# A change to a kernel

A Trainium2 kernel in raw Bass. Each change is traced through the code before it is run; then its result is given, and at the end why.

## The inputs

From the reference program:

~~~python
D_MODEL = 1024
BATCH = 1
SEQ = 256
DEPTH = 1
CHUNK = 64
Q_BLOCK = 128
MEM_LEN = 256
EPS = 1e-6
MLA_HEADS = 4
MLA_Q_RANK = 256
MLA_KV_RANK = 128
MLA_NOPE = 64
MLA_ROPE = 32
MLA_V = 128
ROPE_THETA = 10000.0
FOX_HEADS = 4
FOX_DIM = 64
CHK_HEADS = 4
CHK_DIM = 64
CHK_LEFT = 8
BAND = (CHK_LEFT + 1) * CHUNK
REL_MAX = 128
REL_SIZE = (CHUNK - 1) + REL_MAX + 1
A_WIDTH = MLA_HEADS * MLA_V
B_WIDTH = FOX_HEADS * FOX_DIM
C_WIDTH = CHK_HEADS * CHK_DIM
MIX_WIDTH = A_WIDTH + B_WIDTH + C_WIDTH
IN_SIZES = (MLA_Q_RANK, MLA_KV_RANK, MLA_ROPE,
            B_WIDTH, B_WIDTH, B_WIDTH, FOX_HEADS,
            C_WIDTH, C_WIDTH, C_WIDTH)
IN_WIDTH = sum(IN_SIZES)
IN_SPLIT_POINTS = tuple(int(v) for v in np.cumsum(IN_SIZES)[:-1])
CROSS_HEADS = 4
CROSS_DIM = 128
CROSS_WIDTH = CROSS_HEADS * CROSS_DIM
FFN_HIDDEN = ((-(-(8 * D_MODEL) // 3) + 255) // 256) * 256
DEPTH_2 = 2
N_EVEN = (DEPTH_2 + 1) // 2
N_ODD = DEPTH_2 // 2
GM_GROUPS = 4
GM_CH = D_MODEL // 8
def setup_inputs(seed=0):
    out = dict(first_inputs(seed))
    for name, value in second_inputs(seed + 1).items():
        if name != "x":
            out[name + "_2"] = value
    return out
def setup_inputs(seed=0):
    import zlib
    import numpy as np
    out = dict(_drawn_inputs(seed))
    spreads = {}
    factors = {'norm_cross': 8.0,
     'norm_mem': 6.01,
     'norm_mix_2': 5.898,
     'norm_ffn_2': 38.6,
     'ev_g_v_2': 41.723,
     'ev_b_s_2': 30.842,
     'ev_pool_scale_2': 22.169,
     'od_lam_q1_2': 64.0,
     'od_lam_k1_2': 64.0,
     'od_lam_q2_2': 131.375,
     'od_lam_k2_2': 7.397,
     'od_g_sub_2': 200.0,
     'final_norm_2': 22.5,
     'norm_ffn': 5.046}
    for name, (base, spread) in spreads.items():
        noise = np.random.default_rng([zlib.crc32(name.encode()), seed]).standard_normal(out[name].shape)
        drawn = base * np.exp(spread * noise) if base else spread * noise
        out[name] = jnp.asarray(drawn.astype(out[name].dtype))
    for name, factor in factors.items():
        out[name] = (out[name] * factor).astype(out[name].dtype)
    return out
~~~

## The kernel

This version passes the check below. Parts that the changes do not touch are left out, as marked.

~~~python
from contextlib import ExitStack
import numpy as np
import concourse.bass as bass
from concourse import mybir
P = 128
D = 1024
KT = D // P
T = 256
NB = T // P
EPS = 1e-6
NEG = -1e30
MLA_H, NOPE, ROPE, MLA_V = 4, 64, 32, 128
QK = NOPE + ROPE
FFN = 2816
FT = FFN // P
HEADS8, TOPK, NKEYS = 8, 16, 128
SETS = 2 * HEADS8
TILES = NKEYS
SUB = 2.0 ** -40
SUB_MAX = 2.0 ** 26
SUM_MAX = 3.4028234663852886e38 * SUB * SUB
LAM_INIT = 0.8 - 0.6 * float(np.exp(-0.3))
WINDOWS = (2, 4, 8, 16)
F32 = mybir.dt.float32
I32 = mybir.dt.int32
U32 = mybir.dt.uint32
F32R = mybir.dt.float32r
ALU = mybir.AluOpType
ACT = mybir.ActivationFunctionType
AX = mybir.AxisListType.X
SLOTS = 3
SLOT = 4096
E_SLOTS = 3
STEP = 6
CANDS = 16 + 7 * 8 + 8
GROUP = 4
P_SLOTS = 4
CHOICE_TILES, GATE_TILES = 20, 12
EARLY = CHOICE_TILES + GATE_TILES
LATE = TILES - EARLY
COLS = {}
_at = 0
for _name, _n in (("norm_mix", 8), ("q_norm", 2), ("kv_norm", 1), ("out_norm", 8), ("norm_cross", 8),
                  ("norm_mem", 8), ("norm_ffn", 8), ("final_norm", 8), ("c", 8), ("ada_b", 96),
                  ("norm_mix_2", 16), ("norm_ffn_2", 16), ("g_v", 4), ("pool_scale", 4), ("b_s", 4),
                  ("g_sub", 1), ("final_norm_2", 8), ("f_bias", 4)):
    COLS[_name] = (_at, _n)
    _at += _n
NCOLS = _at
def _plan():
    ada = [("ada", l, j) for l in range(2) for j in range(12)]
    order = [("win", i) for i in range(5)] + [("mla",), ("ck",), ("cv",)]
    for name in [("wo", 0), ("wo", 1), ("wcq",), ("wco",)] + [("gu", i) for i in range(FT // 2)] + [("down", i) for i in range(6)]:
        order += [name, ada.pop(0)]
    for name in [("ev", 0), ("ev", 1), ("ev", 2)]:
        order += [name, ada.pop(0)]
    order += [("evs",), ("evo", 0), ("evo", 1)] + [("pq", 0, i) for i in range(4)]
    order += [("od", i) for i in range(6)] + [("odo", 0), ("odo", 1)] + [("pq", 1, i) for i in range(4)]
    return order
STREAM = _plan()
WIN = (0, 416, 928, 1188, 1700, 1956)
IN_PARTS = [("od", i) for i in range(1, 6)]
SIZE = {("mla",): 2 * 384 + 768, ("evs",): 1024, ("down", 5): 2048}
SIZE |= {("win", i): KT * (WIN[i + 1] - WIN[i]) for i in range(5)}
def gate_steps(g):
    every = range(GATE_TILES * KT * g // (T // GROUP), GATE_TILES * KT * (g + 1) // (T // GROUP))
    return [(CHOICE_TILES + n, [s % KT for s in every if s // KT == n]) for n in sorted({s // KT for s in every})]
VALUES = [*range(CHOICE_TILES, EARLY), *range(CHOICE_TILES), *range(EARLY, TILES)]
def program(nc, d, out):
    ctx = ExitStack()
    with ctx:
        def sb(name, n, dt=F32):
            return ctx.enter_context(nc.sbuf_tensor(name, [P, n], dt))
        sems = {}
        def sem(name):
            if name not in sems:
                sems[name] = ctx.enter_context(nc.semaphore(name))
            return sems[name]
        shared = (("HN", NB * D), ("HT", KT * T), ("ring", SLOTS * SLOT),
                  ("arena", T * NKEYS))
        with ExitStack() as whole_floats:
            hn_flat, ht_flat, ring, arena = [whole_floats.enter_context(nc.sbuf_tensor(name, [P, n], F32))[:, :] for name, n in shared]
        hn_r, ht_r, ring_r = [sb(f"{name}_rounded", n, F32R)[:, :] for name, n in shared[:3]]
        parts_at = 13600
        sb("arena_before", parts_at)
        parts_r = sb("parts", 3 * SLOT, F32R)[:, :]
        sb("arena_behind", T * NKEYS - parts_at - 3 * SLOT)
        HN = hn_flat.rearrange("p (b n) -> p b n", b=NB)
        HT = ht_flat.rearrange("p (k t) -> p k t", k=KT)
        X = sb("X", NB * D)[:, :].rearrange("p (b n) -> p b n", b=NB)
        cols = sb("cols", NCOLS)
        ident = sb("ident", P)[:, :]
        iota = sb("iota", P)[:, :]
        MOD = sb("MOD", 96)
# ... lines 95 to 99 left out
        ps = ctx.enter_context(nc.psum_tensor("ps", [P, 8, 512], F32))
        def col(name, i=0, n=None):
            a, w = COLS[name]
            return cols[:, a + i:a + i + (w if n is None else n)]
        class Region:
            def __init__(self, at=0):
                self.at = at
            def take(self, n, dt=None):
                a = arena[:, self.at:self.at + n]
                self.at += n
                assert self.at <= T * NKEYS, self.at
                return a if dt is None else a.bitcast(dt)
        def r3(a, n):
            return a.rearrange("p (a b) -> p a b", a=n)
# ... lines 114 to 183 left out
        ch = Region()
        early = r3(ch.take(CHOICE_TILES * T), CHOICE_TILES)
        early_t = early.rearrange("p i t -> p t i")
        pq_t = r3(ch.take(SETS * T), SETS)
# ... lines 188 to 204 left out
        assert max(two.at, three.at, ch.at) <= keys_at
        gates = arena[:, CHOICE_TILES * T:].rearrange("p (t i) -> p t i", i=TILES - CHOICE_TILES)
        ones = sb("ones", P)[:, :]
        eps = small[:, 0:1]
# ... lines 209 to 219 left out
        def norm(src, dst, segs, junk=None):
            return dict(src=src, dst=dst, segs=segs, junk=junk or dst)
        whole = [(0, D)]
        NORMS = {
# ... lines 224 to 239 left out
        for k, (name, n) in enumerate(NORMS.items()):
            n["no"], n["col"] = k, at
            at += 2 * len(n["segs"])
        assert at <= 76, at
        ss, rms, rstd = stat[:, 0:76], stat[:, 76:152], stat[:, 152:228]
        def widths(segs):
            groups = []
            for i, (lo, hi) in enumerate(segs):
                if groups and groups[-1][2] == hi - lo:
                    groups[-1][1] += 1
                else:
                    groups.append([i, i + 1, hi - lo])
            return groups
        PAIRED = (0, 2, 1, 3)
# ... lines 254 to 294 left out
        ATT = {"self": [unit_of(k, b) for k in ("mla", "fox", "chk") for b in range(NB)],
# ... lines 296 to 304 left out
        tile_no = {}
        chunk_no = {name: i for i, name in enumerate(STREAM)}
        released = {}
        def weights(name):
            s = chunk_no[name] % SLOTS
            return ring[:, s * SLOT:s * SLOT + SIZE.get(name, SLOT)]
        def weights_low(name):
            s = chunk_no[name] % SLOTS
            return ring_r[:, s * SLOT:(s + 1) * SLOT]
        def weights_high(name):
            return w_high[:, split_no[name] % 2]
        def wait_weights(eng, name):
            i = chunk_no[name]
            eng.wait_ge(sem(f"arrived{i % SLOTS}"), 16 * (i // SLOTS + 1))
        def tile(name):
            return ps[:, tile_no[name] % 8, :]
        def wait_tile(eng, name):
            i = tile_no[name]
            eng.wait_ge(sem(f"filled{i % 8}"), i // 8 + 1)
            return tile(name)
        def drained(ins, name):
            ins.then_inc(sem(f"drained{tile_no[name] % 8}"), 1)
# ... lines 327 to 331 left out
        exp_vh = r3(ring_r[:, 8 * D:10 * D], 2)
        meanwhile = r3(ring[:, 0:3 * D], GATE_TILES)
        pre_u = r3(ring[:, 6 * D:10 * D], P_SLOTS)
        ht_high = r3(ring_r[:, 10 * D:12 * D], KT)
        ht_low = r3(ht_r, KT)
# ... lines 337 to 341 left out
        NG = T // GROUP
        block = ctx.enter_context(nc.Block())
        @block.tensor
        def _(pe):
            def claim(name):
                i = len(tile_no)
                tile_no[name] = i
                if i >= 8:
                    pe.wait_ge(sem(f"drained{i % 8}"), i // 8)
                return ps[:, i % 8, :]
            def publish(ins, name):
                ins.then_inc(sem(f"filled{tile_no[name] % 8}"), 1)
                return sem(f"filled{tile_no[name] % 8}"), tile_no[name] // 8 + 1
            def in_parts(out_, w, x, first, last):
                for i, (p, q) in enumerate(((w[0], x[0]), (w[0], x[1]), (w[1], x[0]))):
                    mm = pe.matmul(out_, p, q, start=(first and i == 0), stop=(last and i == 2))
                return mm
            def parts(name):
                pe.wait_ge(sem("ht_parts"), 1)
                pe.wait_ge(sem("weights_low"), split_no[name] + 1)
                return r3(weights_high(name), KT), r3(weights_low(name), KT)
            def rows_in_parts(name):
                w = parts(name)
                for b in range(NB):
                    t = claim((name, b))
                    for k in range(KT):
                        mm = in_parts(t, [h[:, k, b * P:(b + 1) * P] for h in ht_parts], [p[:, k, :] for p in w], k == 0, k == KT - 1)
                    released[name] = publish(mm, (name, b))
            def rows(chunk, name, src, w, n, nk=KT):
                for b in range(NB):
                    t = claim((name, b))
                    for k in range(nk):
                        mm = pe.matmul(t[:, 0:n], src[:, k, b * P:(b + 1) * P], w[:, k, :],
                                       start=(k == 0), stop=(k == nk - 1))
                    released[chunk] = publish(mm, (name, b))
            def turned(chunk, name, src, w, n):
                for i in range(n // 256):
                    t = claim((name, i))
                    for j in range(2):
                        for k in range(KT):
                            mm = pe.matmul(t[:, j * T:(j + 1) * T], w[:, k, i * 256 + j * P:i * 256 + (j + 1) * P],
                                           src[:, k, :], start=(k == 0), stop=(k == KT - 1))
                    released[chunk] = publish(mm, (name, i))
            def turn(norm, nk=KT):
                n = NORMS[norm]
                for b in range(NB):
                    pe.wait_ge(sem("normed"), NB * n["no"] + b + 1)
                    for i in range(0, nk, 4):
                        t = claim((norm, b, i))
                        for k in range(i, min(i + 4, nk)):
                            mm = pe.transpose(t[:, (k - i) * P:(k - i + 1) * P], n["dst"](b)[:, k * P:(k + 1) * P], ident)
                        publish(mm, (norm, b, i))
            def turn_heads(name, src, width, heads):
                for b in range(NB):
                    for i in range(0, heads, 4):
                        t = claim((name, b, i))
                        for h in range(i, i + 4):
                            mm = pe.transpose(t[0:width, (h - i) * P:(h - i + 1) * P],
                                              src[:, b, h * width:(h + 1) * width], ident)
                        publish(mm, (name, b, i))
            def scores(u):
                for half in range(2):
                    t = claim(("s", u["no"], half))
                    for m in range(2):
                        pairs = u["qk"][2 * half + m]
                        for i, (q, k) in enumerate(pairs):
                            mm = pe.matmul(t[:, m * T:(m + 1) * T], q, k, start=(i == 0), stop=(i == len(pairs) - 1))
                    publish(mm, ("s", u["no"], half))
            def turn_probs(u):
                pe.wait_ge(sem("probs"), u["no"] + 1)
                for half in range(2):
                    t = claim(("pt", u["no"], half))
                    for m in range(2):
                        for kb in range(NB):
                            mm = pe.transpose(t[:, (2 * m + kb) * P:(2 * m + kb + 1) * P],
                                              u["p"][:, 2 * half + m, kb * P:(kb + 1) * P], ident)
                    publish(mm, ("pt", u["no"], half))
            def values(u):
                pe.wait_ge(sem("probs_turned"), u["no"] + 1)
                t = claim(("o", u["no"]))
                for m in range(4):
                    for kb in range(NB):
                        mm = pe.matmul(t[:, m * u["dv"]:(m + 1) * u["dv"]], u["pt"][:, m, kb, :], u["v"](kb, m),
                                       start=(kb == 0), stop=(kb == NB - 1))
                publish(mm, ("o", u["no"]))
            def attention(units):
                scores(units[0])
                scores(units[1])
                for i, u in enumerate(units):
                    turn_probs(u)
                    if i + 2 < len(units):
                        scores(units[i + 2])
                    values(u)
            def fold(l, j):
                i = 12 * l + j
                pe.wait_ge(sem("ada_summed"), i + 1)
                t = claim(("ada", l, j))
                for c in range(4):
                    mm = pe.matmul(t[:, c:c + 1], acc_ada[:, i % 4, c * P:(c + 1) * P], ones[:, 0:1], start=True, stop=True)
                publish(mm, ("ada", l, j))
            ada_left = [(l, j) for l in range(2) for j in range(12)]
            def next_fold():
                fold(*ada_left.pop(0))
            def spread(name, diag, n=8):
                pe.wait_ge(sem("diag"), SPREADS[name] + 1)
                for i in range(0, n, 4):
                    t = claim(("spread", name, i))
                    for k in range(i, i + 4):
                        mm = pe.matmul(t[:, (k - i) * P:(k - i + 1) * P], ones, diag[:, k * P:(k + 1) * P], start=True, stop=True)
                    publish(mm, ("spread", name, i))
# ... lines 452 to 468 left out
            for half in range(2):
                for b in range(NB):
                    t = claim(("mkv", half, b))
                    mm = pe.matmul(t[:, 0:384], lat_t[:, 2, b * P:(b + 1) * P], w[:, 768 + half * 384:768 + (half + 1) * 384],
                                   start=True, stop=True)
                    released[("mla",)] = publish(mm, ("mkv", half, b))
            pe.wait_ge(sem("h_ready"), H_READY["mem"])
            wait_weights(pe, ("ck",))
# ... lines 477 to 507 left out
            for b in range(NB):
                for half in range(2):
                    t = claim(("wco", b, half))
                    for k in range(4):
                        mm = pe.matmul(t, cross_t[:, k, b * P:(b + 1) * P], w[:, k, half * 512:(half + 1) * 512],
                                       start=(k == 0), stop=(k == 3))
                    released[("wco",)] = publish(mm, ("wco", b, half))
            turn("ffn")
            pe.wait_ge(sem("h_ready"), H_READY["ffn"])
            for i in range(FT // 2):
                name = ("gu", i)
                wait_weights(pe, name)
                turned(name, name, HT, r3(weights(name), KT), 512)
                next_fold()
            pe.wait_ge(sem("act_ready"), FT // 2)
            down = [claim(("down", b, half)) for b in range(NB) for half in range(2)]
            for c in range(6):
                name = ("down", c)
                wait_weights(pe, name)
                nk = 4 if c < 5 else 2
                w = r3(weights(name), nk)
                for k in range(nk):
                    kt = 4 * c + k
                    for b in range(NB):
                        for half in range(2):
                            mm = pe.matmul(down[2 * b + half], act_t[:, kt, b * P:(b + 1) * P], w[:, k, half * 512:(half + 1) * 512],
                                           start=(kt == 0), stop=(kt == FT - 1))
                            if kt == FT - 1:
                                released[name] = publish(mm, ("down", b, half))
                if c < 5:
                    mm.then_inc(sem("down_read"), 1)
                    released[name] = (sem("down_read"), c + 1)
                if c < 4:
                    next_fold()
            for _ in range(2):
                next_fold()
            spread("end1", diag_f)
            def experts(l):
                turn(f"peer_{l}")
                pe.wait_ge(sem("h_ready"), H_READY[f"peer_{l}"])
                for i in range(4):
                    name = ("pq", l, i)
                    wait_weights(pe, name)
                    for j in range(2):
                        h = 2 * i + j
                        turned(name, (name, j), HT, r3(weights(name), KT)[:, :, j * 256:(j + 1) * 256], 256)
                        pe.wait_ge(sem("keys_loaded"), 16 * (l + 1))
                        pe.wait_ge(sem("stored"), STORED[f"pq_{l}_{h}"])
                        t = claim((f"sc_{l}", h))
                        for s in range(2):
                            for b in range(NB):
                                mm = pe.matmul(t[:, (2 * s + b) * P:(2 * s + b + 1) * P], pq_t[:, 2 * h + s, b * P:(b + 1) * P],
                                               keys_t[:, 2 * h + s, :], start=True, stop=True)
                        publish(mm, (f"sc_{l}", h))
                for bank in range(8):
                    pe.wait_ge(sem(f"drained{bank}"), (len(tile_no) - 1 - bank) // 8 + 1)
                def early_scores(n, steps):
                    if 0 in steps:
                        pe.wait_ge(sem(f"early_u{n % P_SLOTS}_arrived"), 16 * (l * EARLY // P_SLOTS + n // P_SLOTS + 1))
                        if n >= 2:
                            pe.wait_ge(sem("early_kept"), l * EARLY + n - 1)
                    for k in steps:
                        mm = pe.matmul(ps[:, 4 + n % 2, 0:T], pre_u[:, n % P_SLOTS, k * P:(k + 1) * P], HT[:, k, :],
                                       start=(k == 0), stop=(k == KT - 1))
                    if KT - 1 in steps:
                        mm.then_inc(sem("expert_scored"), 1)
                for n in range(CHOICE_TILES):
                    early_scores(n, range(KT))
                pe.wait_ge(sem("chosen"), l + 1)
                for b in range(NB):
                    t = claim((f"slots_{l}", b))
                    for a in range(3):
                        mm = pe.transpose(t[:, a * P:(a + 1) * P], chosen[:, a, b, :], ident)
                    publish(mm, (f"slots_{l}", b))
                for bank in range(8):
                    pe.wait_ge(sem(f"drained{bank}"), (len(tile_no) - 1 - bank) // 8 + 1)
                def gate_products(g):
                    u = g % 2
                    pe.wait_ge(sem("hot"), l * NG + g + 1)
                    if g >= 2:
                        pe.wait_ge(sem("gates_kept"), l * NG + g - 1)
                    for t in range(GROUP):
                        mm = pe.matmul(ps[:, 6 + u, t * P:(t + 1) * P], hot[:, u, 1, t, :], hot[:, u, 0, t, :],
                                       start=True, stop=True)
                    mm.then_inc(sem("gates_made"), 1)
                for g in range(NG):
                    gate_products(g)
                    for n, steps in gate_steps(g):
                        early_scores(n, steps)
                pe.wait_ge(sem("early_kept"), (l + 1) * EARLY)
                spread(f"g2_{l}", hn_flat)
                pe.wait_ge(sem("g2_row"), l + 1)
                for bank in range(8):
                    pe.wait_ge(sem(f"drained{bank}"), (len(tile_no) - 1 - bank) // 8 + 1)
                def expert_scores(j, ready):
                    pe.wait_ge(sem("expert_u"), ready)
                    for k in range(KT):
                        c = slice(k * P, (k + 1) * P)
                        mm = in_parts(ps[:, 4 + j % 2, 0:T], (exp_uh[:, j % 2, c], exp_ul[:, j % E_SLOTS, c]),
                                           (ht_high[:, k, :], ht_low[:, k, :]), k == 0, k == KT - 1)
                    mm.then_inc(sem("expert_scored"), 1)
                def expert_values(j, ready, first=False, last=False):
                    pe.wait_ge(sem("expert_gated"), ready)
                    pe.wait_ge(sem("expert_v"), ready)
                    for b in range(NB):
                        for half in range(2):
                            t, c = slice(b * P, (b + 1) * P), slice(half * 512, (half + 1) * 512)
                            mm = in_parts(ps[:, 2 * b + half, :], (act_h[:, j % 2, t], act_l[:, j % 2, t]),
                                               (exp_vh[:, j % 2, c], exp_vl[:, j % E_SLOTS, c]), first, last)
                    mm.then_inc(sem("expert_used"), 1)
                base = l * TILES
                pe.wait_ge(sem("ht_split"), l + 1)
                pe.sem_inc(sem("expert_used"), 1)
                for n in range(EARLY - 1):
                    expert_values(n, base + n + 1, first=(n == 0))
                expert_scores(EARLY, l * LATE + 1)
                expert_values(EARLY - 1, base + EARLY)
                turns = (LATE - 2) // STEP
                with pe.Fori(0, turns) as i:
                    for j in range(STEP):
                        n = EARLY + j
                        expert_scores(n + 1, i * STEP + (l * LATE + j + 2))
                        expert_values(n, i * STEP + (base + n + 1))
                for n in range(EARLY + turns * STEP, TILES):
                    if n + 1 < TILES:
                        expert_scores(n + 1, l * LATE + n + 2 - EARLY)
                    expert_values(n, base + n + 1, last=(n == TILES - 1))
            turn("mix_0")
            pe.wait_ge(sem("h_ready"), H_READY["mix_0"])
            wait_weights(pe, ("ev", 0))
# ... lines 638 to 664 left out
            for b in range(NB):
                t = claim(("spatial", b))
                for g in range(4):
                    mm = pe.matmul(t[:, g * P:(g + 1) * P], vn[:, b, g * P:(g + 1) * P], ws_m[:, g, :], start=True, stop=True)
                released[("evs",)] = publish(mm, ("spatial", b))
            pe.wait_ge(sem("h_ready"), H_READY["even_y"])
            spread("g1_0", hn_flat)
# ... lines 672 to 696 left out
        def _(act):
            own = [0]
            def step(ins):
                own[0] += 1
                ins.then_inc(sem("act_steps"), 1)
            def settle():
                act.wait_ge(sem("act_steps"), own[0])
            def root(name, x=None):
                n = NORMS[name]
                ns = len(n["segs"])
                for b in range(NB):
                    if x is not None:
# ... lines 709 to 720 left out
            def store(dst, name, func=ACT.Copy, src=None):
                t = wait_tile(act, name)
                ins = act.activation(dst, t if src is None else src(t), func)
                drained(ins, name)
            def stored(name):
                last = name_of_last[0]
                i = tile_no[last]
                act.wait_ge(sem(f"drained{i % 8}"), i // 8 + 1)
                act.sem_inc(sem("stored"), 1)
            name_of_last = [None]
            def put(dst, name, func=ACT.Copy, src=None):
                store(dst, name, func, src)
                name_of_last[0] = name
            def high_part(name):
                n = split_no[name]
                wait_weights(act, name)
                if n >= 2:
                    s, v = released[IN_PARTS[n - 2]]
                    act.wait_ge(s, v)
                act.activation(weights_high(name), weights(name), ACT.Copy).then_inc(sem("weights_high"), 1)
            def soft(u):
                k = u["no"] % 3
                act.wait_ge(sem("maxima"), u["no"] + 1)
                for m in range(4):
                    ins = act.activation(u["p"][:, m, :], u["s"][:, m, :], ACT.Exp, bias=mx[:, k, m:m + 1], accum_out=sums[:, k, m:m + 1])
                ins.then_inc(sem("probs"), 1)
            def put_probs(u):
                for half in range(2):
                    put(u["pt"][:, 2 * half:2 * half + 2].rearrange("p m a q -> p (m a q)"), ("pt", u["no"], half))
                i = tile_no[("pt", u["no"], 1)]
                act.wait_ge(sem(f"drained{i % 8}"), i // 8 + 1)
                act.sem_inc(sem("probs_turned"), 1)
            def attention(units):
                soft(units[0])
                for i, u in enumerate(units):
                    if i + 1 < len(units):
                        soft(units[i + 1])
                    put_probs(u)
# ... lines 759 to 783 left out
                for b in range(NB):
                    put(mkv[:, b, half * 384:(half + 1) * 384], ("mkv", half, b), src=lambda t: t[:, 0:384])
            stored("mla")
            for i in range(2):
                put(cross_k[:, 2 * i:2 * i + 2].rearrange("p a t -> p (a t)"), ("ck", i))
            act.wait_ge(sem("forget_in"), 1)
            step(act.activation(fz[:, 2], fz[:, 1], ACT.Exp))
            settle()
            act.activation(fz[:, 3], fz[:, 2], ACT.Ln, bias=unit).then_inc(sem("forget_ln"), 1)
            for name, dst in (("mq_t", mq_t), ("mk_t", mk_t)):
                for b in range(NB):
                    put(dst[0:QK, :, b * P:(b + 1) * P], (name, b, 0), src=lambda t: r3(t[0:QK, :], 4))
                    i = tile_no[(name, b, 0)]
                    act.wait_ge(sem(f"drained{i % 8}"), i // 8 + 1)
                    act.sem_inc(sem("heads_turned"), 1)
            for b in range(NB):
                put(cross_v[:, b, :], ("cv", b))
            stored("cv")
            attention(ATT["self"])
            act.wait_ge(sem("y_ready"), 1)
            root("y")
            root("cross", "wo")
            for i in range(2):
                put(cross_q[:, 2 * i:2 * i + 2].rearrange("p a t -> p (a t)"), ("wcq", i))
            stored("wcq")
            attention(ATT["cross"])
            for b in range(NB):
                put(cross_t[:, :, b * P:(b + 1) * P], ("cross_t", b, 0), src=lambda t: r3(t, 4))
                i = tile_no[("cross_t", b, 0)]
                act.wait_ge(sem(f"drained{i % 8}"), i // 8 + 1)
                act.sem_inc(sem("heads_turned"), 1)
            root("ffn", "wco")
            for i in range(FT // 2):
                if i >= 2:
                    act.wait_ge(sem("act_ready"), i - 1)
                put(silu_g[:, i % 2], (("gu", i), 0), ACT.Silu)
                t = tile_no[(("gu", i), 0)]
                act.wait_ge(sem(f"drained{t % 8}"), t // 8 + 1)
                act.sem_inc(sem("silu"), 1)
            root("end1", "down")
            def experts(l):
                root(f"peer_{l}", f"mix_{l}")
                for i in range(4):
                    for j in range(2):
                        h = 2 * i + j
                        put(pq_t[:, 2 * h:2 * h + 2].rearrange("p a t -> p (a t)"), ((("pq", l, i), j), 0))
                        stored(f"pq_{l}_{h}")
                        put(sc[:, 2 * h:2 * h + 2].rearrange("p s b n -> p (s b n)"), (f"sc_{l}", h))
                        stored(f"sc_{l}_{h}")
                def keep_scores(n):
                    act.wait_ge(sem("expert_scored"), l * TILES + n + 1)
                    dst = early[:, n] if n < CHOICE_TILES else meanwhile[:, n - CHOICE_TILES]
                    act.activation(dst, ps[:, 4 + n % 2, 0:T], ACT.Gelu).then_inc(sem("early_kept"), 1)
                for n in range(CHOICE_TILES):
                    keep_scores(n)
                act.wait_ge(sem("gate_in"), l + 1)
                act.activation(chosen_h[:, 2], fin_v.rearrange("p (h b) k -> p h b k", b=NB), ACT.Exp).then_inc(sem("gate_exp"), 1)
                act.wait_ge(sem("slots"), 2 * l + 2)
                for g in range(NG):
                    act.wait_ge(sem("gates_made"), l * NG + g + 1)
                    act.activation(gates[:, g * GROUP:(g + 1) * GROUP, :], r3(ps[:, 6 + g % 2, :], GROUP)[:, :, CHOICE_TILES:], ACT.Copy)\
                       .then_inc(sem("gates_stored"), 1)
                    for n, steps in gate_steps(g):
                        if KT - 1 in steps:
                            keep_scores(n)
                for i in range(0, 8, 4):
                    put(g2_row[:, i * P:(i + 4) * P], ("spread", f"g2_{l}", i))
                i = tile_no[("spread", f"g2_{l}", 4)]
                act.wait_ge(sem(f"drained{i % 8}"), i // 8 + 1)
                act.sem_inc(sem("g2_row"), 1)
                for n in range(1, EARLY + 1):
                    act.wait_ge(sem(f"expert_v{n % E_SLOTS}_arrived"), 16 * (l * len(range(n % E_SLOTS, TILES, E_SLOTS)) + n // E_SLOTS + 1))
                    act.wait_ge(sem("expert_used"), l * (TILES + 1) + n)
                    act.activation(exp_vh[:, n % 2], exp_v[:, n % E_SLOTS], ACT.Copy).then_inc(sem("early_v_high"), 1)
                with act.Fori(0, LATE // 2) as i:
                    for a in range(2):
                        act.wait_ge(sem("expert_scored"), i * 2 + (l * TILES + EARLY + a + 1))
                        act.activation(act_e[:, a, :], ps[:, 4 + a, 0:T], ACT.Gelu).then_inc(sem("expert_act"), 1)
            root("mix_0", "end1")
            for i in range(2):
                put(ug_t[:, 2 * i:2 * i + 2].rearrange("p a t -> p (a t)"), (("ev", 0), i), ACT.Gelu)
            for b in range(NB):
                put(vg[:, b, :], (("ev", 1), b), ACT.Gelu)
            stored("vg")
            for b in range(NB):
                put(pl[:, b, :], (("ev", 2), b))
            put(bs_row.rearrange("p a b -> p (a b)"), ("spread", "b_s", 0))
            stored("ev")
            for g in range(0, 4, 2):
                put(pl_t[:, g:g + 2].rearrange("p a t -> p (a t)"), ("pool", g))
                i = tile_no[("pool", g)]
                act.wait_ge(sem(f"drained{i % 8}"), i // 8 + 1)
                act.sem_inc(sem("pooled"), 1)
            act.wait_ge(sem("v_var"), 1)
            act.activation(bn.rearrange("p (b n) -> p b n", b=2)[:, :, 2:3], bn.rearrange("p (b n) -> p b n", b=2)[:, :, 1:2],
                           ACT.Sqrt, bias=eps).then_inc(sem("v_root"), 1)
            for i in range(0, 8, 4):
                put(diag_2[:, i * P:(i + 4) * P], ("spread", "g1_0", i))
            stored("g1_0")
            experts(0)
            root("mix_1", "peer_0")
            high_part(("od", 1))
            for i in range(6):
                for b in range(NB):
                    put(proj[:, b, i * 512:(i + 1) * 512], (("od", i), b))
                if i + 2 < 6:
                    high_part(("od", i + 2))
                if i in (1, 3):
                    stored(f"od{i}")
            stored("od")
            act.wait_ge(sem("angles"), 1)
# ... lines 895 to 914 left out
        def _(dve):
            own = [0]
            def step(ins):
                own[0] += 1
                ins.then_inc(sem("dve_steps"), 1)
            def settle(but=0):
                if own[0] > but:
                    dve.wait_ge(sem("dve_steps"), own[0] - but)
            def bc(a, n):
                return a.unsqueeze(2).to_broadcast([a.shape[0], a.shape[1], n])
            def scale_block(name, b):
                n = NORMS[name]
                ns = len(n["segs"])
                dve.wait_ge(sem("rooted"), NB * n["no"] + b + 1)
                c = slice(n["col"] + b * ns, n["col"] + (b + 1) * ns)
# ... lines 930 to 953 left out
            def scale(name, blocks=range(NB)):
                for b in blocks:
                    scale_block(name, b)
# ... lines 957 to 975 left out
            def split_ht():
                step(dve.tensor_copy(ht_parts[0], HT))
                settle()
                dve.tensor_tensor(ht_parts[1], HT, ht_parts[0].bitcast(F32), ALU.subtract).then_inc(sem("ht_parts"), 1)
            def low_part(name):
                dve.wait_ge(sem("weights_high"), split_no[name] + 1)
                dve.tensor_tensor(weights_low(name), weights(name), weights_high(name).bitcast(F32), ALU.subtract).then_inc(sem("weights_low"), 1)
            def wait_own_tile(name):
                i = tile_no[name]
                dve.wait_ge(sem(f"drained{i % 8}"), i // 8 + 1)
# ... lines 986 to 1043 left out
            def attention(units):
                soft(units[0])
                soft(units[1])
                for i, u in enumerate(units):
                    if i + 2 < len(units):
                        dve.wait_ge(sem("probs"), u["no"] + 1)
                        soft(units[i + 2])
                    weigh(u)
                wait_own_tile(("o", units[-1]["no"]))
                settle()
            ada_sum = [(l, j) for l in range(2) for j in range(12)]
            ada_put = list(ada_sum)
            def modulation_sum():
# ... lines 1057 to 1074 left out
                dve.sem_inc(sem("ada_summed"), 1)
                released[name] = (sem("ada_summed"), i + 1)
            def modulation_put():
                l, j = ada_put.pop(0)
                name = ("ada", l, j)
                t = wait_tile(dve, name)
                at_ = 48 * l + 4 * j
                drained(dve.tensor_tensor(MOD[:, at_:at_ + 4], t[:, 0:4], col("ada_b", at_, 4), ALU.add), name)
                return name
            def mod(l, i):
                return MOD[:, 48 * l + 8 * i:48 * l + 8 * i + 8]
            def mod_gain(g, l, i):
                step(dve.scalar_tensor_tensor(out=vec[:, 16 * l + 8 * (i > 1):16 * l + 8 * (i > 1) + 8], in0=mod(l, i), scalar=1.0,
                                              in1=g, op0=ALU.add, op1=ALU.mult))
                settle()
                return vec[:, 16 * l + 8 * (i > 1):16 * l + 8 * (i > 1) + 8]
            def diagonal(name, dst, v, n=8):
                settle()
                dve.tensor_tensor(r3(dst[:, 0:n * P], n), ident.unsqueeze(1).to_broadcast([P, n, P]), bc(v, P), ALU.mult)\
                   .then_inc(sem("diag"), 1)
            def rotate(dst1, dst2, x1, x2, c, s, tmp):
                settle()
                for i, (x, y) in enumerate(((x1, c), (x2, s), (x1, s), (x2, c))):
                    step(dve.tensor_tensor(tmp[i], x, y, ALU.mult))
                settle()
                step(dve.tensor_tensor(dst1, tmp[0], tmp[1], ALU.subtract))
                step(dve.tensor_tensor(dst2, tmp[2], tmp[3], ALU.add))
# ... lines 1102 to 1199 left out
            def experts(l):
# ... lines 1201 to 1204 left out
                def best_16(chains):
                    others = len(chains) - 1
                    for op in range(5):
                        for src, rest, v, at_ in chains:
# ... lines 1209 to 1295 left out
                def gate_early(g):
                    dve.wait_ge(sem("gates_stored"), l * NG + g + 1)
                    if g == 0:
                        dve.wait_ge(sem("early_kept"), l * EARLY + CHOICE_TILES)
                    part = early_t[:, g * GROUP:(g + 1) * GROUP, :]
                    dve.tensor_tensor(part, r3(ps[:, 6 + g % 2, :], GROUP)[:, :, 0:CHOICE_TILES], part, ALU.mult).then_inc(sem("gates_kept"), 1)
                for g in range(NG):
                    one_hots(g)
# ... lines 1304 to 1308 left out
                def high(dst, src):
                    return dve.tensor_copy(dst, src)
                def low(dst, src, h):
                    return dve.tensor_tensor(dst, src, h.bitcast(F32), ALU.subtract)
                settle()
                dve.wait_ge(sem("early_kept"), (l + 1) * EARLY)
                step(high(ht_high, HT))
                settle()
# ... lines 1317 to 1319 left out
                def u_arrived(n, turn=None):
                    count = 16 * (l * LATE // E_SLOTS + (n - EARLY) // E_SLOTS + 1)
                    dve.wait_ge(sem(f"expert_u{n % E_SLOTS}_arrived"), count if turn is None else turn * (16 * STEP // E_SLOTS) + count)
                def v_arrived(n, turn=None):
                    count = 16 * (l * len(range(n % E_SLOTS, TILES, E_SLOTS)) + n // E_SLOTS + 1)
                    dve.wait_ge(sem(f"expert_v{n % E_SLOTS}_arrived"), count if turn is None else turn * (16 * STEP // E_SLOTS) + count)
                def early_expert(n):
                    if n < GATE_TILES:
                        ins = dve.tensor_tensor(act_e[:, n % 2], meanwhile[:, n], gates[:, :, n], ALU.mult)
                        step(ins)
                        x = act_e[:, n % 2]
                        settle()
                    else:
                        x = early[:, n - GATE_TILES]
                    step(high(act_h[:, n % 2], x))
                    u = n + 2
# ... lines 1336 to 1341 left out
                    low(act_l[:, n % 2], x, act_h[:, n % 2]).then_inc(sem("expert_gated"), 1)
                    if n == GATE_TILES - 1:
                        dve.sem_inc(sem("early_read"), 1)
                    if u >= EARLY:
# ... lines 1346 to 1358 left out
                def expert(j, turn=None, more_u=True, more_v=True):
                    def at_(n, each=1):
                        return n if turn is None else turn * (STEP * each) + n
                    n = at_(j - CHOICE_TILES)
                    done = split_base + 4 * (j - EARLY)
                    dve.wait_ge(sem("expert_act"), at_(l * LATE + j - EARLY + 1))
# ... lines 1365 to 1486 left out
            step(dve.memset(vec[:, 58:59], EPS * SUB * SUB))
            step(dve.tensor_scalar(vec[:, 56:57], col("g_sub"), 1.0 - LAM_INIT, None, ALU.mult))
            scale("mix_1")
            g = mod_gain(col("norm_mix_2", 8, 8), 1, 1)
            gain("mix_1", HT, g, mod(1, 0))
            split_ht()
            for i in range(1, 6):
                low_part(("od", i))
            dve.wait_ge(sem("lam_exp"), 1)
            step(dve.tensor_tensor(vec[:, 57:58], lam2[:, 1:2], lam2[:, 0:1], ALU.subtract))
            settle()
            for i in (2, 3):
                step(dve.tensor_scalar(coef[:, i:i + 1], vec[:, 57:58], LAM_INIT, None, ALU.subtract))
            dve.wait_ge(sem("rotation"), 2)
            for a in range(2):
                dve.wait_ge(sem("stored"), STORED[f"od{2 * a + 1}"])
                for b in range(NB):
                    x = proj[:, b, a * D:(a + 1) * D].rearrange("p (m n) -> p m n", m=16)
                    y = dqk[:, a, b, :].rearrange("p (m n) -> p m n", m=16)
                    c = ang[:, 5, b, :].unsqueeze(1).to_broadcast([P, 16, 32])
                    s = ang[:, 4, b, :].unsqueeze(1).to_broadcast([P, 16, 32])
                    rotate(y[:, :, 0:32], y[:, :, 32:64], x[:, :, 0:32], x[:, :, 32:64], c, s, [r3(rt3[:, i, :], 16) for i in range(4)])
                settle()
                dve.sem_inc(sem("roped"), 1)
            attention(ATT["diff"])
            step(dve.tensor_scalar(do, do, SUB, SUB_MAX, ALU.mult, ALU.min))
            settle()
            step(dve.tensor_scalar(do, do, -SUB_MAX, None, ALU.max))
            settle()
            dve.sem_inc(sem("y_ready"), 1)
            scale("sub")
            gain("sub", HT, vec[:, 56:57].to_broadcast([P, 8]))
            diagonal("g1_1", diag_3, mod(1, 2))
            dve.wait_ge(sem("stored"), STORED["g1_1"])
            add_to_x([((b, i), (("odo", i), b)) for i in range(2) for b in range(NB)],
                     rt3.rearrange("p a n -> p (a n)"), "peer_1")
            experts(1)
            diagonal("end2", diag_3, col("final_norm_2"))
            scale("end2")
            end_rows("end2", HN)
        @block.sync
        def _(sp):
            sp.dma_start(X.rearrange("p b n -> p (b n)"), d["x"]).then_inc(sem("x_loaded"), 16)
            sp.dma_start(cols[:, :], d["cols"]).then_inc(sem("consts"), 16)
            sp.dma_start(ident, d["perm"][:, 0:P]).then_inc(sem("consts"), 16)
            sp.dma_start(iota, d["perm"][:, P:2 * P]).then_inc(sem("consts"), 16)
            def load(i):
                name = STREAM[i]
                if i >= SLOTS:
                    s, v = released[STREAM[i - SLOTS]]
                    sp.wait_ge(s, v)
                sp.dma_start(weights(name), d["stream"][i, :, 0:SIZE.get(name, SLOT)]).then_inc(sem(f"arrived{i % SLOTS}"), 16)
            def load_experts(l):
                for j in range(SLOTS):
                    i = chunk_no[("pq", l, 3)] - j
                    s, v = released[STREAM[i]]
                    sp.wait_ge(s, v)
                base = l * TILES
                base_v = l * (TILES + 1)
                u, v = d["experts_u"][l], d["experts_v"][l]
                def fetch_early(n):
                    if n >= P_SLOTS:
                        sp.wait_ge(sem("expert_scored"), base + n - P_SLOTS + 1)
                    sp.dma_start(pre_u[:, n % P_SLOTS], u[n]).then_inc(sem(f"early_u{n % P_SLOTS}_arrived"), 16)
                def fetch_u(s, src, free=None):
                    if free is not None:
                        sp.wait_ge(sem("expert_scored"), free)
                    sp.dma_start(exp_u[:, s, :], src).then_inc(sem(f"expert_u{s}_arrived"), 16)
                def fetch_v(s, src, free=None):
                    if free is not None:
                        sp.wait_ge(sem("expert_used"), free)
                    sp.dma_start(exp_v[:, s, :], src).then_inc(sem(f"expert_v{s}_arrived"), 16)
                for n in range(P_SLOTS):
                    fetch_early(n)
                for n in range(E_SLOTS):
                    fetch_v(n, v[VALUES[n]])
                for n in range(P_SLOTS, EARLY):
                    fetch_early(n)
                for n in range(E_SLOTS, EARLY):
                    fetch_v(n % E_SLOTS, v[VALUES[n]], base_v + n - E_SLOTS + 2)
                    if n == GATE_TILES + E_SLOTS:
                        sp.wait_ge(sem("early_read"), l + 1)
                        for j in range(EARLY, EARLY + E_SLOTS):
                            fetch_u(j % E_SLOTS, u[j])
                turns = LATE // STEP - 1
                for n in range(EARLY, EARLY + STEP):
                    if n >= EARLY + E_SLOTS:
                        fetch_u(n % E_SLOTS, u[n], base + n - E_SLOTS + 1)
                    fetch_v(n % E_SLOTS, v[n], base_v + n - E_SLOTS + 2)
                with sp.Fori(1, turns + 1) as i:
                    for j in range(STEP):
                        n, s = EARLY + j, (EARLY + j) % E_SLOTS
                        at_ = bass.ds(i * STEP + n, 1)
                        fetch_u(s, u[at_].rearrange("o p n -> (o p) n"), i * STEP + (base + n - E_SLOTS + 1))
                        fetch_v(s, v[at_].rearrange("o p n -> (o p) n"), i * STEP + (base_v + n - E_SLOTS + 2))
                sp.wait_ge(sem("expert_used"), (l + 1) * (TILES + 1))
            def load_keys(l):
                sp.dma_start(keys_t.rearrange("p s n -> p (s n)"), d["keys"][l]).then_inc(sem("keys_loaded"), 16)
            load(0)
            sp.dma_start(mem.rearrange("p b n -> p (b n)"), d["mem"]).then_inc(sem("mem_loaded"), 16)
            load(1)
            sp.dma_start(arena[:, 0:3 * 2 * T], d["masks"]).then_inc(sem("masks"), 16)
            sp.dma_start(rot.rearrange("p b n -> p (b n)"), d["rot"]).then_inc(sem("masks"), 16)
            sp.dma_start(relb.rearrange("p b h k -> p (b h k)"), d["rel"]).then_inc(sem("masks"), 16)
            sp.dma_start(pos_i[:, :], d["pos"]).then_inc(sem("masks"), 16)
            for i in range(2, len(STREAM)):
                name = STREAM[i]
                if name == ("evs",):
                    sp.wait_ge(sem("x_ready"), X_READY["end1"])
                    sp.dma_start(pool_mat.rearrange("p s g t -> p (s g t)"), d["pool"]).then_inc(sem("pool_mat"), 16)
                    sp.dma_start(tri_2, d["masks"][:, 4 * T:4 * T + P]).then_inc(sem("pool_mat"), 16)
                if name == ("evs",):
                    load_keys(0)
                if name == ("od", SLOTS):
                    sp.wait_ge(sem("x_ready"), X_READY["peer_0"])
                    load_keys(1)
                load(i)
                if name in (("pq", 0, 3), ("pq", 1, 3)):
                    load_experts(name[1])
                if name == ("pq", 0, 3):
                    sp.dma_start(causal_3.rearrange("p b k -> p (b k)"), d["masks"][:, 0:2 * T]).then_inc(sem("consts3"), 16)
                    sp.dma_start(inv_f, d["inv_f"]).then_inc(sem("consts3"), 16)
                    sp.dma_start(lam_in.rearrange("p a n -> p (a n)"), d["lam"]).then_inc(sem("consts3"), 16)
            sp.wait_ge(sem("x_ready"), X_READY["end2"])
            for b in range(NB):
                sp.dma_start(out[0, b * P:(b + 1) * P, :], HN[:, b, :]).then_inc(sem("written"), 16)
            sp.wait_ge(sem("written"), 16 * NB)
H_READY = {n: i + 1 for i, n in enumerate(("mix", "lat", "mem", "y", "cross", "ffn", "mix_0", "even_y", "peer_0", "mix_1", "sub", "peer_1"))}
X_READY = {n: NB * (i + 1) for i, n in enumerate(("wo", "wco", "down", "end1", "mix_0", "peer_0", "mix_1", "peer_1", "end2"))}
STORED = {n: i + 1 for i, n in enumerate(("pc", "win", "mla", "cv", "wcq", "vg", "ev", "g1_0", *(f"{n}_0_{i}" for i in range(HEADS8) for n in ("pq", "sc")),
                                          "od1", "od3", "od", "g1_1", *(f"{n}_1_{i}" for i in range(HEADS8) for n in ("pq", "sc"))))}
SPREADS = {n: i for i, n in enumerate(("end1", "b_s", "g1_0", "g2_0", "g1_1", "g2_1", "end2"))}
def _tiles(w):
    k, n = w.shape
    return w.reshape(k // P, P, n).transpose(1, 0, 2).reshape(P, -1)
def _layout(a):
    f = np.float32
    m = {k: np.asarray(v) for k, v in a.items()}
    stream = np.zeros((len(STREAM), P, SLOT), f)
    w_in, ckv, gu, down = m["w_in"][0], m["w_ckv"][0], m["w_gu"][0], m["w_down"][0]
    ev, od = m["ev_w_in_2"][0], m["od_w_in_2"][0]
    for i, name in enumerate(STREAM):
        kind, j = name[0], name[1] if len(name) > 1 else 0
        c = slice(512 * j, 512 * j + 512)
        if kind == "win":
# ... lines 1632 to 1654 left out
        elif kind == "evo":
            t = _tiles(m["ev_w_out_2"][0][:, c])
        elif kind == "pq":
            t = _tiles(m["peer_w_q_2"][name[1]].reshape(D, -1)[:, 512 * name[2]:512 * name[2] + 512])
        elif kind == "od":
# ... lines 1660 to 1664 left out
    def cv(x):
        return np.asarray(x).reshape(-1, P).T
# ... lines 1667 to 1705 left out
def kernel(**inputs):
    import concourse.bacc as bacc
    from concourse.bass_utils import run_bass_kernel_spmd
    arrays = {k: np.ascontiguousarray(v) for k, v in _layout(inputs).items()}
    nc = bacc.Bacc("TRN2", target_bir_lowering=False, num_devices=1)
    d = {k: nc.dram_tensor(f"in_{k}", v.shape, mybir.dt.from_np(v.dtype), kind="ExternalInput").ap() for k, v in arrays.items()}
    out = nc.dram_tensor("out_0", (1, T, D), F32, kind="ExternalOutput").ap()
    program(nc, d, out)
    r = run_bass_kernel_spmd(nc, [{f"in_{k}": v for k, v in arrays.items()}], core_ids=[0])
    return r.results[0]["out_0"]
~~~

## The check

Each version is built for the chip and then run in the instruction-level simulator with its race detector on. The run must end, and the outputs must be finite and agree with the reference within bounds. A version can fail by a data race, a semaphore race, a deadlock, NaN or inf, wrong values, a read of memory that it has not written, or a refusal by the build. The simulator fills memory that was never written with NaN and refuses most reads of bytes that still belong to an earlier tile. The race detector takes semaphore waits and drains, with what follows from them, as order. Queue order serves between TensorE's matmuls and transposes, except in the row-tile case below; on another engine it does not order a compute instruction's write after an earlier compute instruction's read, whatever the distance. It also counts as data races, when nothing orders them, two engines on one PSUM bank and 32-partition quadrant, reads included; two matmuls from different row tiles of one tiling mode into one bank and quadrant; and two Pool instructions in which different Q7 cores both read or both write the same 16 partitions, the cores being counted from each operand's start partition. A wait on an engine's compute instruction covers its earlier compute instructions. Most reads of SBUF or PSUM bytes last written under another tensor's name are refused, padding included.

## Change 1, to the kernel above

~~~diff
--- before.py
+++ after.py
@@ -35,7 +35,8 @@
 CANDS = 16 + 7 * 8 + 8
 GROUP = 4
 P_SLOTS = 4
-CHOICE_TILES, GATE_TILES = 20, 12
+CHOICE_TILES, GATE_TILES = 14, 12
+AFTER_CHOICE, AFTER_EXP = 12, 8
 EARLY = CHOICE_TILES + GATE_TILES
 LATE = TILES - EARLY
 COLS = {}
@@ -563,7 +564,7 @@
                     pe.wait_ge(sem(f"drained{bank}"), (len(tile_no) - 1 - bank) // 8 + 1)
                 def early_scores(n, steps):
                     if 0 in steps:
-                        pe.wait_ge(sem(f"early_u{n % P_SLOTS}_arrived"), 16 * (l * EARLY // P_SLOTS + n // P_SLOTS + 1))
+                        pe.wait_ge(sem(f"early_u{n % P_SLOTS}_arrived"), 16 * (l * len(range(n % P_SLOTS, EARLY, P_SLOTS)) + n // P_SLOTS + 1))
                         if n >= 2:
                             pe.wait_ge(sem("early_kept"), l * EARLY + n - 1)
                     for k in steps:
@@ -571,7 +572,7 @@
                                        start=(k == 0), stop=(k == KT - 1))
                     if KT - 1 in steps:
                         mm.then_inc(sem("expert_scored"), 1)
-                for n in range(CHOICE_TILES):
+                for n in range(AFTER_CHOICE):
                     early_scores(n, range(KT))
                 pe.wait_ge(sem("chosen"), l + 1)
                 for b in range(NB):
@@ -581,6 +582,8 @@
                     publish(mm, (f"slots_{l}", b))
                 for bank in range(8):
                     pe.wait_ge(sem(f"drained{bank}"), (len(tile_no) - 1 - bank) // 8 + 1)
+                for n in range(AFTER_CHOICE, CHOICE_TILES):
+                    early_scores(n, range(KT))
                 def gate_products(g):
                     u = g % 2
                     pe.wait_ge(sem("hot"), l * NG + g + 1)
@@ -834,10 +837,12 @@
                     act.wait_ge(sem("expert_scored"), l * TILES + n + 1)
                     dst = early[:, n] if n < CHOICE_TILES else meanwhile[:, n - CHOICE_TILES]
                     act.activation(dst, ps[:, 4 + n % 2, 0:T], ACT.Gelu).then_inc(sem("early_kept"), 1)
-                for n in range(CHOICE_TILES):
+                for n in range(AFTER_EXP):
                     keep_scores(n)
                 act.wait_ge(sem("gate_in"), l + 1)
                 act.activation(chosen_h[:, 2], fin_v.rearrange("p (h b) k -> p h b k", b=NB), ACT.Exp).then_inc(sem("gate_exp"), 1)
+                for n in range(AFTER_EXP, CHOICE_TILES):
+                    keep_scores(n)
                 act.wait_ge(sem("slots"), 2 * l + 2)
                 for g in range(NG):
                     act.wait_ge(sem("gates_made"), l * NG + g + 1)
@@ -1537,10 +1542,6 @@
                     sp.wait_ge(s, v)
                 sp.dma_start(weights(name), d["stream"][i, :, 0:SIZE.get(name, SLOT)]).then_inc(sem(f"arrived{i % SLOTS}"), 16)
             def load_experts(l):
-                for j in range(SLOTS):
-                    i = chunk_no[("pq", l, 3)] - j
-                    s, v = released[STREAM[i]]
-                    sp.wait_ge(s, v)
                 base = l * TILES
                 base_v = l * (TILES + 1)
                 u, v = d["experts_u"][l], d["experts_v"][l]
@@ -1556,7 +1557,15 @@
                     if free is not None:
                         sp.wait_ge(sem("expert_used"), free)
                     sp.dma_start(exp_v[:, s, :], src).then_inc(sem(f"expert_v{s}_arrived"), 16)
-                for n in range(P_SLOTS):
+                def chunk_read(i):
+                    s, v = released[("pq", l, i)]
+                    sp.wait_ge(s, v)
+                chunk_read(1)
+                chunk_read(2)
+                for n in range(P_SLOTS // 2):
+                    fetch_early(n)
+                chunk_read(3)
+                for n in range(P_SLOTS // 2, P_SLOTS):
                     fetch_early(n)
                 for n in range(E_SLOTS):
                     fetch_v(n, v[VALUES[n]])
~~~

### Trace

1. The hunks in order.
- Constants: `CHOICE_TILES` 20→14, `AFTER_CHOICE, AFTER_EXP = 12, 8`. `EARLY` 32→26, `LATE` 96→102. Arena views `pq_t` and `gates` shift.
- `early_scores`: the `early_u` count for layer 1 changes.
- PE: scores 0..11 run before `chosen`, and 12, 13 after the slots tiles drain. Banks 4 and 5.
- ACT: 8 `keep_scores` before the Exp, 6 after.
- SP: the three released waits leave the head of `load_experts`. `chunk_read` 1, 2, two fetches, `chunk_read` 3, two fetches.

2. Loop trips. PE: `turns = (LATE - 2) // STEP` = 100//6 = 16; the Fori covers n = 26..121 and the tail 122..127. SP: `LATE // STEP - 1` = 16 after n = 26..31, so 32..127, exact. ACT: 51 trips of two, with EARLY even, so `ps[:, 4 + a]` matches `4 + j % 2`. EARLY % 3 is 2 as before; `l*LATE//E_SLOTS` = 34, exact. `VALUES` is 14..25, 0..13, 26..127, which is 128 entries. These agree.

3. `early_u` counts. Over n = 0..25, slots 0 and 1 receive 7 loads each and slots 2 and 3 receive 6. The old `l * EARLY // 4` would give 6 for all. The new `len(range(n % P_SLOTS, EARLY, P_SLOTS))` gives 7, 7, 6, 6. In layer 1, slot 0 waits 16*8, which is the eighth load. Closed.

4. Arena. `early` is 14*256 = 3584 floats; `pq_t` follows. `gates` starts at 3584 with 32768-3584 = 29184 = 256*114, so the rearrange holds. `ch.at` falls by 1536, so the assert against `keys_at` still holds. The rest of `ch` shifts with the start of `gates`; its lines are partly left out. Gates index `at_(j - CHOICE_TILES)` agrees with the ACT slice `[:, :, CHOICE_TILES:]`.

5. Does the SP overwrite a weight chunk early? STREAM has 8 entries, then 21 pairs (50), 3 pairs (56), evs 56, evo 57 and 58. So pq of layer 0 is 59..62, on ring slots 2, 0, 1, 2. od is 63..68, odo 69 and 70, and pq of layer 1 is 71..74, again 2, 0, 1, 2. `pre_u` is `ring[:, 6*D:10*D]`: slots 0 and 1 cover 6144..8191, inside ring slot 1, which holds pq 2. Slots 2 and 3 cover 8192..10239, inside ring slot 2, which holds pq 3. `chunk_read(2)` precedes the first pair and `chunk_read(3)` the second. `fetch_v` still follows all three. Closed.

6. Deadlock? ACT keeps 0..7, which PE scored among 0..11. PE at n = 11 needs `early_kept` 10, while ACT stops at 8 until `gate_in`. PE therefore stalls at n = 10 (needs 9) until the Exp is done. `gate_in` comes from DVE selection, fed by `sc` tiles already published. After the Exp, ACT keeps 8, 9, and PE scores 10, 11 and goes on to `chosen`. ACT keep(12) waits for a PE score that needs `drained` of the slots tiles. No printed ACT line drains them, so the drain falls to DVE. No cycle is seen.

7. Correction to the ordering in step 6: PE needs `early_kept` l*EARLY+10 before score 11, so tiles 0..9 are read when it issues. Nothing yet says tiles 10 and 11 are read. They sit in banks 4 and 5.

8. What protects banks 4 and 5 when the slots tiles are claimed? PE does `pe.wait_ge(sem("chosen"), l + 1)`, then `claim((f"slots_{l}", b))`, whose wait is on `drained{i % 8}` only. `keep_scores` increments `early_kept`, not `drained`. Before the change ACT kept all 20 tiles and then ran the Exp with `gate_exp`, so `chosen` (if it follows `gate_exp`) carried those reads. Now the Exp follows only keep 7, and `chosen` carries 0..7. The ACT reads of tiles 10 and 11 have no printed edge to the slots transposes.

9. Does a slots tile land on bank 4 or 5? Inside `experts`, `turn` claims 4 and the chunks 16, so slots are tiles N+20 and N+21, banks (N+4)%8 and (N+5)%8. A clash needs N%8 in {7, 0, 1}. `experts` claims 24 in all, which is 0 mod 8. N cannot be formed exactly, because lines 452-468, 477-507, 638-664 and 672-696 are left out. A rough tally with the usual tile per projection and five per attention unit gives about 175 before layer 0. 175 is 7 mod 8, and one or two more give 0 or 1: all three clash. Layer 1 adds a further shift of about 2, a second chance to meet the banks.

10. If they meet, a PE transpose writes the bank while ACT may still read scores 10 or 11. The Trainium skill's PSUM page states that a TensorE write and a ScalarE read on one bank and quadrant collide, whatever the columns. The later `drained` loop cannot help, since it counts tiles only.

11. Remaining places. Scores 12 and 13 follow the drain of both slots tiles and `early_kept` 11 and 12, so they are safe. `gate_products` uses banks 6 and 7 after that loop. `gate_early` waits `l * EARLY + CHOICE_TILES`, met by keep 13. `gate_steps` begins at tile 14, bank 4, after kept 13. `fetch_v` at n = 15 waits `early_read`, raised after tile 11. Closed.

12. Weighing. Counts, ring slots and arena sizes close. The one lost order is the ACT read of early tiles 10 and 11 against the slots transposes, which `chosen` used to carry. It becomes a fault where the rotation puts a slots tile on bank 4 or 5. The tally leans that way but rests on left-out lines. The forecast is a PSUM data race between PE and ACT, with a pass possible if the rotation misses those banks.

Verdict before the run: it fails with a data race (chance of passing: 39 in 100).

### Result

The version failed with a data race.

~~~text
PsumBankConflict: PSUM bank conflict (core 0): PE WRITE(ps) and the earlier Activation READ(ps) both use PSUM bank 4, partitions 0-31, and nothing orders them: the earlier instruction is Activation instruction #517 and engine PE is only synchronized with Activation instructions through #516.
Prior Instruction I-6745 : ACT Activation wait:S[expert_scored]>=139 out=[dt.float32@arena_set+2560:[[32768, 128], [1, 256]]] in=[dt.float32@ps_set+2048:[[4096, 128], [1, 256]], 0, 1, 0] func=ActivationFunctionType.Gelu  update:S[early_kept]++1
Current Instruction I-4327 :  PE Matmult wait:S[drained4]>=36 out=[dt.float32@ps_set+2048:[[4096, 128], [1, 128]]] in=[dt.float32@ident_set:[[128, 128], [1, 128]], dt.float32@arena_set+23936:[[32768, 128], [1, 128]]] start_tensor_calc=True stop_tensor_calc=True is_transpose=True tile_size=(128, 128) tile_position=(0, 0) 
~~~

## Trying a fix

Steps 8 to 10 found this. The Activation wait `expert_scored` >= 139 is 128 + 10 + 1: `keep_scores(10)` of layer 1, on bank 4. The PE's `drained4` >= 36 counts tiles only. The PE must wait for all `AFTER_CHOICE` kept tiles before claiming the slots tiles.

~~~diff
--- before.py
+++ after.py
@@ -576,4 +576,5 @@
                     early_scores(n, range(KT))
                 pe.wait_ge(sem("chosen"), l + 1)
+                pe.wait_ge(sem("early_kept"), l * EARLY + AFTER_CHOICE)
                 for b in range(NB):
                     t = claim((f"slots_{l}", b))
~~~

The wait covers the reads of tiles 10 and 11, so either slots tile may use bank 4 or 5. ACT can keep 8 to 11 after its Exp without any slots tile, so no cycle arises. Increments 13 and 14 need later PE scores and follow the wait. Layer 0 ran through with the new counts; what remains is a fault of layer 1 or of left-out lines hidden behind this one. Chance of passing: 88 in 100.

The patched version passed the check.

The pass confirms that the missing order was the fault. The patched version was not run on a chip. The patch cures it and keeps every hunk, but gives up the overlap of ACT's last keeps with the slots transposes in both layers. "must wait for all `AFTER_CHOICE` kept tiles" is too strong: the message proves the need for tile 10 only, and tile 11 matters where a slots tile takes bank 5. The hunks were not tested one by one.

## Why change 1 failed

`claim` waits only on `drained`, while `keep_scores` increments only `early_kept`, so the tile counter does not protect the early scores. The kernel before the change kept all 20 tiles before the Exp, and `chosen` then likely carried those reads; the DVE lines that raise it are left out.

The Trainium skill's PSUM page states that a TensorE write and a ScalarE read on one bank and quadrant at the same time raise `PSUM_COLLISION`, and that colliding readers mostly get wrong data. A chip has the same missing edge, so it can be harmed when the timing overlaps (not run).

The trace in hindsight. Steps 7 and 8 decided it: ten keeps were ordered, tiles 10 and 11 were not. Step 9 was a guess resting on left-out lines: "about 175 before layer 0" and "all three clash". The message belongs to layer 1, where tile 292 is N+20 or N+21, so N is 272 or 271, 0 or 7 mod 8. That no layer 0 conflict came first suggests that layer 0 misses banks 4 and 5, so the tally is likely off. The result settles that layer 1 meets bank 4; whether it also meets bank 5 stays open. Step 8's reliance on `chosen` following `gate_exp`, and step 6's claim that DVE drains the slots tiles, also rest on left-out lines. Step 11 is wrong that `fetch_v` at n = 15 waits for `early_read`: that wait comes after it and holds back the `fetch_u` loads that follow, which has no bearing on this fault. The patched version passed with one added wait, so the run showed no second fault behind the first.

To carry over. When a change moves engine reads of PSUM behind the event that a later wait depended on, recount which reads that wait still covers before another claim rotates onto the same banks, in every layer, since the tile counter may reach them only in a later one.
